# A change to a kernel

A Trainium2 kernel in raw Bass. Each change is traced through the code before it is run; then its result is given, and at the end why.

## The inputs

From the reference program:

~~~python
D_MODEL = 2048
BATCH = 1
SEQ = 512
DEPTH = 1
DEC_BATCH = 8
DEC_SEQ = 8
PAST_LEN = 2048
PAGE_SIZE = 128
ATT_HEADS = 16
ATT_HEAD_DIM = 64
D_ATT = ATT_HEADS * ATT_HEAD_DIM
Q_BLOCK = 128
D_SSM = D_MODEL
SSM_HEAD_DIM = 64
SSM_HEADS = D_SSM // SSM_HEAD_DIM
SSM_GROUPS = 8
SSM_STATE = 128
CONV_WIDTH = 4
CONV_DIM = D_SSM + 2 * SSM_GROUPS * SSM_STATE
SSD_CHUNK = 128
PEER_HEADS = 8
N_KEYS = 128
N_EXPERTS = N_KEYS * N_KEYS
PK_DIM = 256
PK_HALF = PK_DIM // 2
PK_TOPK = 16
PEER_BLOCK = 128
IN_SIZES = (D_ATT, D_ATT, D_ATT, ATT_HEADS, D_SSM, CONV_DIM, SSM_HEADS, D_MODEL, D_MODEL)
N_IN = 3 * D_ATT + ATT_HEADS + D_SSM + CONV_DIM + SSM_HEADS + 2 * D_MODEL
DEEPNORM_ALPHA = (2 * DEPTH) ** 0.25
DEEPNORM_BETA = (8 * DEPTH) ** -0.25
NORM_EPS = 1e-5
CACHE_FORGET_BIAS = 7.0
kernel_name = 'fox_mamba2_peer_hybrid_step'
~~~

The reference program's inputs, by name, type and shape:

~~~text
x_prompt: float32 [1, 512, 2048]
x_sample: float32 [8, 8, 2048]
cache_k: float32 [1, 160, 128, 16, 64]
cache_v: float32 [1, 160, 128, 16, 64]
cache_logf: float32 [1, 160, 128, 16]
state_ssm: float32 [1, 8, 32, 64, 128]
state_conv: float32 [1, 8, 3, 4096]
page_table: int32 [8, 16]
w_in: float32 [1, 2048, 13360]
b_fgate: float32 [1, 16]
conv_w: float32 [1, 4, 4096]
conv_b: float32 [1, 4096]
dt_bias: float32 [1, 32]
a_log: float32 [1, 32]
d_skip: float32 [1, 32]
ssm_norm_w: float32 [1, 2048]
w_br_att: float32 [1, 1024, 2048]
w_br_ssm: float32 [1, 2048, 2048]
w_out: float32 [1, 2048, 2048]
ln1_g: float32 [1, 2048]
ln1_b: float32 [1, 2048]
w_query: float32 [1, 2048, 2048]
sub_keys: float32 [1, 8, 2, 128, 128]
expert_u: float32 [1, 16384, 2048]
expert_v: float32 [1, 16384, 2048]
ln2_g: float32 [1, 2048]
ln2_b: float32 [1, 2048]
~~~

## The kernel

This version passes the check below. Parts that the changes do not touch are left out, as marked.

~~~python
from contextlib import ExitStack
import concourse.bass as bass
from concourse import mybir
F32 = mybir.dt.float32
F32R = mybir.dt.float32r
I32 = mybir.dt.int32
U32 = mybir.dt.uint32
ALU = mybir.AluOpType
ACT = mybir.ActivationFunctionType
AX = mybir.AxisListType.X
ds = bass.ds
P = 128
D = 2048
KT = D // P
TP, NB, TB = 512, 8, 8
TS = NB * TB
T = TP + TS
HALF = T // 2
AH, DH = 16, 64
DA = AH * DH
SH, SG, SR, SN = 32, 8, 4, 128
PAGES, PAGE = 16, 128
PH, NK, TOPK = 8, 128, 16
PICKS = PH * TOPK
# ... lines 25 to 27 left out
LOW = -3.0e38
# ... lines 29 to 31 left out
class Tools:
# ... lines 33 to 35 left out
    def pool_sem(self, name):
        return self.whole.enter_context(self.nc.semaphore(name))
    def sem(self, name):
        self.sems.append(self.ctx.enter_context(self.nc.semaphore(name)))
        return self.sems[-1]
    def run(self, stage, *args):
        self.last_ctx, self.last_sems = self.ctx, self.sems
        self.ctx, self.sems, self.held = ExitStack(), [], {}
        stage(self.nc, self, *args)
        self.last_ctx.close()
# ... lines 46 to 48 left out
    def close(self):
        with self.nc.Block() as block:
            @block.gpsimd
            def _(pool):
# ... lines 53 to 64 left out
        sb = lambda n, s, d=F32: ctx.enter_context(nc.sbuf_tensor(n, s, d))
# ... lines 66 to 76 left out
def project_and_prompt(nc, tl, io, dr, early):
# ... lines 78 to 92 left out
    with ExitStack() as ctx:
        sb = lambda n, s, d=F32: ctx.enter_context(nc.sbuf_tensor(n, s, d))
# ... lines 95 to 101 left out
        acc = ctx.enter_context(nc.psum_tensor("a_acc", [P, 8, 512], F32))
# ... lines 103 to 108 left out
        item_done = tl.sem("a_item_done")
# ... lines 110 to 170 left out
        q_out = tl.sem("d_q_out")
# ... lines 172 to 183 left out
        stage = [flat(out[:, :, :]), flat(vout[:, 0, :, :]), flat(vout[:, 1, :, :]), flat(w[:, 2:4, :])]
# ... lines 185 to 191 left out
        with nc.Block() as block:
            @block.sync
            def _(sp):
# ... lines 195 to 243 left out
            def _(pe):
# ... lines 245 to 276 left out
                def scores(r, s):
                    k, b = s // QB, s % QB
                    n = (b + 1) * P
                    if b == 0:
                        pe.wait_ge(q_out, 4 * r + k + 1)
                    if type(r) is not int or s >= 2:
                        pe.wait_ge(e_out, STEPS * r + s - 1)
                    nc.tensor.matmul(p_s[:, s % 2, 0:n], qa[:, k % 2, b * P:n], ka[:, k % 2, 0:n], start=True, stop=True).then_inc(s_out, 1)
# ... lines 285 to 330 left out
            def _(act):
# ... lines 332 to 454 left out
            def _(dve):
# ... lines 456 to 631 left out
            def _(pool):
# ... lines 633 to 689 left out
def mamba_and_samples(nc, tl, io, dr, early):
    FACN = 5 * 3 * SR
# ... lines 692 to 694 left out
    QS, VS = HQ // 4, DA // 4
    NLOAD = 16 * (1 + 4 + 1)
    CH = [(i * P, P) for i in range(4)] + [(TP, TS)]
    with ExitStack() as ctx:
        sb = lambda n, s, d=F32: ctx.enter_context(nc.sbuf_tensor(n, s, d))
# ... lines 700 to 703 left out
        tf = sb("c_tf", [P, SG, FACN])
# ... lines 705 to 745 left out
        const_in = tl.sem("c_const_in")
# ... lines 747 to 770 left out
        q_in = [tl.sem(f"e_q_in{k}") for k in range(2)]
# ... lines 772 to 774 left out
        q_out = tl.sem("e_q_out")
# ... lines 776 to 793 left out
        with nc.Block() as block:
            @block.sync
            def _(sp):
# ... lines 797 to 854 left out
            def _(pool):
# ... lines 856 to 882 left out
            def _(dve):
# ... lines 884 to 999 left out
                def outputs(b):
# ... lines 1001 to 1003 left out
                    for i in range(2):
                        tv = e_ps[:, 2, i * P:(i + 1) * P].rearrange("p (s c) -> p s c", c=QS)
# ... lines 1006 to 1057 left out
            def _(act):
# ... lines 1059 to 1100 left out
            def _(pe):
# ... lines 1102 to 1166 left out
                def scores(b, u):
                    if u == 0:
                        pe.wait_ge(sn_out, b + 1)
                        pe.wait_ge(rev_out, 1)
                    if u == 2 and b:
                        pe.wait_ge(d_out, b)
                    bank = e_ps[:, u, :]
                    for c in range(4 * u, 4 * u + 4):
                        m = PAGES * b + c
                        pe.wait_ge(k_in[m % RK], 16 * (m // RK) + 16)
                        for i in range(2):
                            for s in range(4):
                                j = 2 * s + i
                                rows = slice(QS * s, QS * s + QS)
                                last = nc.tensor.matmul(bank[rows, (c % 4) * PAGE:(c % 4 + 1) * PAGE],
                                                        qp[:, j * P + QS * s:j * P + QS * s + QS], kr[:, m % RK, j * P:(j + 1) * P],
                                                        start=(i == 0 and c % 4 == 0), stop=False, skip_group_check=True)
                        last.then_inc(k_used, 1)
                    nc.tensor.matmul(bank, sel[:, b, :], rev[:, 512 * u:512 * u + 512], start=False, stop=True,
                                     skip_group_check=True).then_inc(s_out, 1)
# ... lines 1187 to 1222 left out
                for g in range(8):
# ... lines 1224 to 1243 left out
                    values_new(g)
                    square_sums(g)
# ... lines 1246 to 1256 stand in the diff
    COLS = ((0, 2 * P), (2 * P, T))
    NX1 = COLS[1][1] - COLS[1][0]
    with ExitStack() as ctx:
        place = lambda c, n, s, d=F32: c.enter_context(nc.sbuf_tensor(n, s, d))
        sb = lambda n, s: place(ctx, n, s)
# ... lines 1262 to 1267 stand in the diff
        xal = place(ctx, "f_xal", [P, KA, T], F32R)
        xah = place(ctx, "f_xah", [P, KA, T], F32R)
        xs, = over(("f_xs", [P, KT, T]))
        x1hA, = over(("f_x1hA", [P, KT, 2 * P], F32R))
        rr, x1T = over(("f_rr", [P, 5, D]), ("f_x1T", [P, KT, T]))
        _, x1l = over(("f_rr_below", [P, 5, D]), ("f_x1l", [P, KT, T], F32R))
# ... lines 1274 to 1286 left out
        acc = ctx.enter_context(nc.psum_tensor("f_acc", [P, 8, 512], F32))
        junk = (x1T[:, :, 2 * P:3 * P], junkB)
# ... lines 1289 to 1293 left out
        const_in = tl.sem("f_const_in")
# ... lines 1295 to 1298 left out
        item_done = tl.sem("f_item_done")
# ... lines 1300 to 1318 left out
        q_out = tl.sem("f_q_out")
# ... lines 1320 to 1325 stand in the diff
        def unit(g, c, i):
# ... lines 1327 to 1332 stand in the diff
            def _(sp):
                def load_item(i):
                    if i >= RW:
                        sp.wait_ge(item_done, i - RW + 1)
                    if i < M2:
                        src = io["w_ba"][2 * i:2 * i + 2].rearrange("a p k c -> p a (k c)")
                        dst = w[:, i % RW, :].rearrange("p (a n) -> p a n", a=2)
                    elif i < O1:
                        src, dst = io["w_bs"][i - M2].rearrange("p k c -> p (k c)"), w[:, i % RW, :]
                    elif i < Q1:
                        g, c, q = out_of(i)
                        src = io["w_out"][:, 4 * q:4 * q + 4, c * 512:c * 512 + 512]
                        dst = w[:, i % RW, :].rearrange("p (k n) -> p k n", n=512)
                    else:
                        src, dst = io["w_query"][(i - Q1) % NTL].rearrange("p k n -> p (k n)"), w[:, i % RW, :]
                    sp.dma_start(dst, src).then_inc(w_in[i % RW], 16)
                def load_gate(s):
                    if s >= 4:
                        sp.wait_ge(mixed, s - 3)
                    sp.dma_start(gate[:, s % 4, :], dr["uT"][(GA0 if s < NTL else GS0) + s % NTL]).then_inc(gate_in[s % 4], 16)
# ... lines 1353 to 1364 left out
                sp.dma_start(ident[:, :], io["ident"]).then_inc(const_in, 16)
                for i in range(RW, ITEMS):
                    load_item(i)
                    if i <= M2:
                        load_gate(2 * i - 2)
# ... lines 1370 to 1375 stand in the diff
                            sp.dma_start(gb[:, b, :], io[name].to_broadcast([P, D])).then_inc(gb_in, 16)
            @block.tensor
            def _(pe):
# ... lines 1379 to 1382 left out
                def merge(step, i, half, ks, hi, lo):
                    if step >= 4:
                        pe.wait_ge(mixed, step - 3)
# ... lines 1386 to 1407 left out
                def out_piece(i):
# ... lines 1409 to 1416 left out
                    for jj, j in enumerate(GROUPS[g]):
                        n = rows_of(j)
                        for kk in range(4):
                            k = 4 * q + kk
                            hi, lo = mixH[:, k, j * P:j * P + n], mixL[:, k, j * P:j * P + n]
# ... lines 1422 to 1425 left out
                    last.then_inc(item_done, 1)
                def query(i):
                    m = i - Q1
                    g = m // NTL
                    lo, hi = COLS[g]
                    if m < 2:
                        pe.wait_ge(summed, (17, 20)[m])
                    if m >= 4:
                        pe.wait_ge(q_out, m - 3)
                    if m == 0:
                        pe.wait_ge(x1_split, 2)
                    if m == NTL:
                        pe.wait_ge(x1_split, 5)
                    for k in range(KT):
                        a, b = wh[:, i % 2, k * P:(k + 1) * P], wl[:, i % RW, k * P:(k + 1) * P]
# ... lines 1441 to 1446 stand in the diff
                        merge(2 * i, i, 0, KA, xah, xal)
                        merge(2 * i + 1, i, 1, KA, xah, xal).then_inc(item_done, 1)
                    elif i < O1:
                        merge(NTL + i - M2, i, 0, KT, xsh, xsl).then_inc(item_done, 1)
                    elif i < Q1:
                        if i == O1:
                            pe.wait_ge(const_in, 16)
                        out_piece(i)
                    else:
# ... lines 1456 to 1461 stand in the diff
                    act.wait_ge(w_in[i % RW], 16 * (i // RW) + 16)
                    if i >= 2:
                        act.wait_ge(item_done, i - 1)
                    for h in range(2):
                        nc.scalar.copy(wh[:, i % 2, h * W // 2:(h + 1) * W // 2], w[:, i % RW, h * W // 2:(h + 1) * W // 2]).then_inc(wh_out, 1)
                def split_xa(q):
                    act.wait_ge(xa_in[q], 16)
                    nc.scalar.copy(xah[:, 2 * q:2 * q + 2, :], xa[:, 2 * q:2 * q + 2, :]).then_inc(xh_out, 1)
                def split_xs(q):
                    act.wait_ge(xs_in[q], 16)
                    nc.scalar.copy(xsh[:, 4 * q:4 * q + 4, :], xs[:, 4 * q:4 * q + 4, :]).then_inc(xh_out, 1)
# ... lines 1473 to 1475 left out
                def mix_hi(n):
                    act.wait_ge(mixed, NTL + n + 1)
                    nc.scalar.copy(mixH[:, n, :], mixT[:, n, :]).then_inc(mixh_out, 1)
# ... lines 1479 to 1494 left out
                def copy_turned(m):
# ... lines 1496 to 1498 left out
                    nc.scalar.copy(x1T[:, 4 * q:4 * q + 4, j * P:j * P + n],
                                   acc[:, 6 + m % 2, :].rearrange("p (a c) -> p a c", c=P)[:, :, 0:n]).then_inc(copied, 1)
                def x1_hi_first(half):
                    act.wait_ge(tok_stored, 32)
                    act.wait_ge(copied, 8)
                    nc.scalar.copy(x1h[0][:, 8 * half:8 * half + 8, :], x1T[:, 8 * half:8 * half + 8, 0:2 * P]).then_inc(x1h_out, 1)
                def x1_hi(j):
                    n = rows_of(j)
                    act.wait_ge(copied, 4 * j + 4)
                    nc.scalar.copy(x1h[1][:, :, (j - 2) * P:(j - 2) * P + n], x1T[:, :, j * P:j * P + n]).then_inc(x1h_out, 1)
                def copy_query(m):
                    lo, hi = COLS[m // NTL]
# ... lines 1511 to 1517 stand in the diff
                    split_xa(q)
                for i in range(ITEMS):
                    if Q1 < i:
                        copy_query(i - Q1 - 1)
# ... lines 1522 to 1545 left out
                    if Q1 <= i < Q1 + 3:
                        square(2 + i - Q1)
                    if i == Q1 + 3:
                        for j in GROUPS[1]:
                            root(j)
                    if Q1 + 4 <= i < Q1 + 7:
# ... lines 1552 to 1557 stand in the diff
                v = nc.vector
                halves = lambda x: x.rearrange("p (h c) -> p h c", h=2)
                def split(i):
                    for h in range(2):
                        dve.wait_ge(wh_out, 2 * i + h + 1)
                        part = slice(h * W // 2, (h + 1) * W // 2)
                        last = v.tensor_tensor(wl[:, i % RW, part], w[:, i % RW, part], wh[:, i % 2, part], ALU.subtract)
                    last.then_inc(w_split, 1)
                def split_xa(q):
                    dve.wait_ge(xh_out, q + 1)
                    k = slice(2 * q, 2 * q + 2)
                    v.tensor_tensor(xal[:, k, :], xa[:, k, :], xah[:, k, :], ALU.subtract).then_inc(xl_out, 1)
                def split_xs(q):
                    dve.wait_ge(xh_out, 4 + q + 1)
                    k = slice(4 * q, 4 * q + 4)
                    v.tensor_tensor(xsl[:, k, :], xs[:, k, :], xsh[:, k, :], ALU.subtract).then_inc(xl_out, 1)
                def mixing(s, i):
                    n = s % NTL
                    src = acc[:, 2 * (s % 4):2 * (s % 4) + 2, 0:HALF]
                    dve.wait_ge(gate_out, s + 1)
                    dve.wait_ge(item_done, i + 1)
# ... lines 1579 to 1588 left out
                def add_residual(g, c, i, item):
# ... lines 1590 to 1596 left out
                    part = rr[0:n, j, c * 512:c * 512 + 512]
# ... lines 1598 to 1623 left out
                def x1_lo_first(half):
# ... lines 1625 to 1627 left out
                    dve.wait_ge(x1h_out, half + 1)
                    v.tensor_tensor(x1l[:, k, 0:2 * P], x1T[:, k, 0:2 * P], x1h[0][:, k, :], ALU.subtract).then_inc(x1_split, 1)
                def x1_lo(j):
                    n = rows_of(j)
                    dve.wait_ge(turned_stored[j], 16)
# ... lines 1633 to 1638 stand in the diff
                    split_xa(q)
                for i in range(ITEMS):
# ... lines 1641 to 1645 left out
                    elif O1 < i <= Q1 and out_of(i - 1)[2] == 3:
                        g, c, _ = out_of(i - 1)
# ... lines 1648 to 1674 left out
                    if i == Q1 + 3:
                        for j in GROUPS[1]:
                            rstd(j)
                    if Q1 + 4 <= i < Q1 + 10:
                        u = i - Q1 - 4
# ... lines 1680 to 1685 stand in the diff
                def store_tile(j):
                    n = rows_of(j)
                    pool.wait_ge(normed, j + 1)
                    pool.dma_start(dr["x1"][j * P:j * P + n, :], rr[0:n, j, :]).then_inc(tok_stored, 16)
# ... lines 1690 to 1694 left out
                def store_query(m):
                    lo, hi = COLS[m // NTL]
                    pool.wait_ge(q_out, m + 1)
                    pool.dma_start(dr["qT"][m % NTL, :, lo:hi], qo[:, m % 4, 0:hi - lo]).then_inc(q_stored[m % 4], 16)
                pool.wait_ge(item_done, O1)
# ... lines 1700 to 1706 left out
                for m in range(NTL):
# ... lines 1708 to 1710 left out
                    if m in (9, 11, 13):
                        store_turned((2, 3, 4)[(9, 11, 13).index(m)])
                for m in range(NTL, 2 * NTL):
                    store_query(m)
                pool.wait_ge(tok_stored, 80)
                for j in range(5):
# ... lines 1717 to 1723 stand in the diff
    ORDER = (0, 4, 1, 2, 3)
# ... lines 1725 to 1735 left out
    SCORES_AT = {1: 1, 2: 3, 3: 6, 4: 11}
# ... lines 1737 to 1740 left out
    with ExitStack() as ctx:
        sb = lambda n, s, d=F32: ctx.enter_context(nc.sbuf_tensor(n, s, d))
# ... lines 1743 to 1750 stand in the diff
        gl = sb("i_gl", [P, 2, 2, NV], F32R)
        tv, ti, tf, bv, bi, ba, bf, ex, ef = over(
            ("i_tv", [P, S, TOPK], F32), ("i_ti", [P, S, TOPK], U32), ("i_tf", [P, S, TOPK], F32), ("i_bv", [P, PH, TOPK], F32),
# ... lines 1754 to 1768 stand in the diff
        vl = sb("i_vl", [P, 2, D], F32R)
        ut = sb("i_ut", [P, RU, KT * P])
# ... lines 1771 to 1777 stand in the diff
        acc = ps[:, 4:8, :].rearrange("p a n -> p (a n)")
        rest = {0: x1[:, 0, :], 4: x1[:, 1, :], 3: x1[:, 0, :], 1: x1[:, 1, :], 2: qt.rearrange("p a b -> p (a b)")}
        sums = {0: acc, 4: acc, 3: sum3[:, :], 1: ps[:, 0:4, :].rearrange("p a n -> p (a n)"), 2: acc}
        const_in = tl.sem("i_const_in")
        gb_in = tl.sem("i_gb_in")
        q_in = tl.sem("i_q_in")
        scored = tl.sem("i_scored")
        s_copied = tl.sem("i_s_copied")
        routed = tl.sem("i_routed")
        best = tl.sem("i_best")
# ... lines 1788 to 1794 stand in the diff
        h_out = tl.sem("i_h_out")
# ... lines 1796 to 1829 left out
        w_flat = dr["Wd"].rearrange("g p r n -> (g p r n)").unsqueeze(1)
        v_rows = io["expert_v"].rearrange("(g p r) d -> g r p d", p=P, r=2)
        adds_by = lambda e: 0 if e < 6 else min(PICKS, (e - 5) * 9 // 8)
        gelu_at = [5] + [4 + 16 * u * 8 // 9 for u in range(1, 8)]
# ... lines 1834 to 1857 stand in the diff
                        sp.wait_ge(gl_out, n - 1)
# ... lines 1859 to 1869 left out
                    sp.dma_start(dr["y"][j * P:j * P + n, :], rest[j][0:n, :]).then_inc(y_out, 16)
# ... lines 1871 to 1877 stand in the diff
                            gate_tiles(0)
# ... lines 1879 to 1882 left out
                for half in range(2):
                    sp.dma_start(x1[half * TS:half * TS + TS, 1, :], dr["x1"][TP:T, :]).then_inc(x1_in[1], 16)
# ... lines 1885 to 1894 left out
                for i, name in enumerate(("ln2_g", "ln2_b")):
                    sp.dma_start(gb[:, i, :], io[name].to_broadcast([P, D])).then_inc(gb_in, 16)
# ... lines 1897 to 1903 left out
                for e in range(4, NE):
# ... lines 1905 to 1909 left out
                    if e == 18:
                        sp.wait_ge(y_out, 16)
                        sp.dma_start(rest[LATE], dr["x1"][LATE * P:LATE * P + P, :]).then_inc(x1_in[0], 16)
                    if e == 22:
                        sp.wait_ge(joined, 1)
                        sp.dma_start(rest[2], dr["x1"][2 * P:3 * P, :]).then_inc(x1_last, 16)
                        store_y(4)
                    if e == 26:
                        sp.wait_ge(y_out, 32)
                        sp.dma_start(rest[1], dr["x1"][P:2 * P, :]).then_inc(x1_in[1], 16)
# ... lines 1920 to 1923 left out
            def _(pe):
# ... lines 1925 to 1936 stand in the diff
                        last.then_inc(scored, 1)
                def dense(lo, hi):
                    for e in range(8 * lo, 8 * hi):
# ... lines 1940 to 1946 left out
                        last.then_inc(e_done, 1)
# ... lines 1948 to 1954 stand in the diff
                    pe.wait_ge(vl_out, e + 1)
                    for i in range(2):
# ... lines 1957 to 1963 left out
                        if e == NE - 1:
# ... lines 1965 to 1971 stand in the diff
                    if p < 5:
                        scores(p)
# ... lines 1974 to 1976 left out
            def _(act):
# ... lines 1978 to 1991 stand in the diff
                    act.wait_ge(e_done, e + 1 + 4)
                    if e >= 4:
                        act.wait_ge(h_stored[m], 16 * (e // 4))
                    nc.scalar.copy(ho[:, m, :], p_h[:, e % 2, 0:ND]).then_inc(h_out, 1)
                    act.wait_ge(h_out, e + 1 + 2)
                    act.dma_start(dr["Ha"][e // 2, :, e % 2, :], ho[:, m, :]).then_inc(h_stored[m], 16)
                def gelus(u):
                    a, b = UN * u, UN * u + UN
                    act.wait_ge(pick_in[u % 2], 256 * (u // 2 + 1))
                    nc.scalar.activation(cf[:, SLOT[LATE], a:b], hs[:, SLOT[LATE], a:b], ACT.Gelu).then_inc(gelu_out, 1)
# ... lines 2002 to 2004 left out
                def gate_hi(n):
# ... lines 2006 to 2008 left out
                    nc.scalar.copy(gh[:, n % 2, :, :], hb[:, n % 2, :, :]).then_inc(gh_out, 1)
                def v_hi(e):
# ... lines 2011 to 2013 left out
                    nc.scalar.copy(vh[:, e % 2, :], ut[:, (e + 2) % RV, :]).then_inc(vh_out, 1)
                def square(j):
                    n, p = rows_of(j), done[j]
                    act.wait_ge(mean_out, p + 1)
                    for q in range(4):
                        act.drain()
                        last = nc.scalar.activation(junk[0:n, :], rest[j][0:n, 512 * q:512 * q + 512], ACT.Square,
                                                    bias=st[0:n, j, 1:2], accum_out=st[0:n, j, 2 + q:3 + q])
                    last.then_inc(squares, 1)
                def root(j):
# ... lines 2024 to 2030 stand in the diff
                            gate(p)
                        if p and SCORES_AT[p] == r:
                            copy_scores(p)
                    if r == 7:
                        act.wait_ge(u_dots, 1)
                        nc.scalar.activation(cf[:, SLOT[0], :], hs[:, SLOT[0], :], ACT.Gelu).then_inc(gelu_out, 1)
                    if r == 12:
                        act.wait_ge(u_dots, 2)
                        nc.scalar.activation(cf[:, SLOT[4], 0:HP], hs[:, SLOT[4], 0:HP], ACT.Gelu).then_inc(gelu_out, 1)
# ... lines 2040 to 2077 left out
            def _(dve):
# ... lines 2079 to 2096 left out
                def one_half(n, half):
                    four = [n, PH, TOPK, TOPK]
                    eq = s1[0:n, :, :].rearrange("p (h k) (a b) -> p h (k a) b", k=2, b=TOPK)
# ... lines 2100 to 2109 left out
                    tfh = tf[0:n, :, :].rearrange("p (h k) a -> p h k a", k=2)[:, :, half, :]
                    v.tensor_tensor(eq, eq, tfh.unsqueeze(2).to_broadcast(four), ALU.mult)
                    dve.drain()
                    v.tensor_reduce(ex[0:n, half, :], eq.rearrange("p h k a -> p (h k) a"), AX, ALU.add)
                    dve.drain()
                def route(p, part):
                    j, n = ORDER[p], rows_of(ORDER[p])
# ... lines 2117 to 2126 stand in the diff
                        cand = s1[0:n, :, :].rearrange("p (h k) (a b) -> p h (k a) b", k=2, b=TOPK)
                        v.tensor_tensor(cand, halves[:, :, 0, :].unsqueeze(3).to_broadcast(four),
                                        halves[:, :, 1, :].unsqueeze(2).to_broadcast(four), ALU.add)
                        dve.drain()
                    wide = lambda i: s1[0:n, 2 * i:2 * i + 2, :].rearrange("p a b -> p (a b)")
                    if part == 2:
                        top16(n, wide, 0, 4, bv, bi)
                    if part == 3:
# ... lines 2135 to 2142 stand in the diff
                        v.scalar_tensor_tensor(ef[0:n, :], ex[0:n, 0, :], float(NK), ex[0:n, 1, :], ALU.mult, ALU.add)
                        dve.drain()
                        v.tensor_copy(ei[0:n, j, :], ef[0:n, :])
                        if j in DENSE:
                            v.tensor_copy(ed[:, DENSE.index(j), :], ef[:, :])
                        if p >= 2:
                            v.tensor_scalar(hx[0:n, j, :], ef[0:n, :], float(ND if j == LATE else NV), tcol[0:n, j - 1:j], ALU.mult, ALU.add)
                        dve.drain().then_inc(routed, 1)
                    if part == 6:
                        dve.wait_ge(gate_e, p + 1)
                        v.tensor_reduce(sm[0:n, 0, :], gv, AX, ALU.add)
                        dve.drain()
                        v.reciprocal(sm[0:n, 1, :], sm[0:n, 0, :])
                        dve.drain()
                        v.tensor_tensor(gv, gv, sm[0:n, 1, :].unsqueeze(2).to_broadcast([n, PH, TOPK]), ALU.mult)
                        dve.drain().then_inc(gates_out, 1)
                def residual(j, count):
                    dve.wait_ge(x1_in[place[j]], count)
# ... lines 2161 to 2245 left out
                def hooks(c):
                    for first, i in SUMS_AT.items():
                        if first <= c < first + PH:
                            sum_gates(i, c - first)
                    for first, p in ROUTE_AT.items():
                        if first <= c < first + 6:
# ... lines 2252 to 2259 stand in the diff
                        dot(0, 8 * c + k, 8 * c + k)
# ... lines 2261 to 2321 left out
            def _(pool):
# ... lines 2323 to 2329 left out
                def scatter(s):
                    i, k = s // PICKS, s % PICKS
                    if k % TOPK == 0:
                        pool.wait_ge(gates_summed, s // TOPK + 1)
# ... lines 2334 to 2337 left out
                def scatters_by(m):
                    return 0 if m < 144 else PICKS * (m - 143) // 88 if m < 232 else min(2 * PICKS, PICKS + m - 231)
                def scatters(m):
# ... lines 2341 to 2347 stand in the diff
                pool.dma_start(ei[TS:P, 4, 0:HP], ei[0:TS, 4, HP:PICKS]).then_inc(moved, 16)
                pool.dma_start(gt[TS:P, 4, 0:HP], gt[0:TS, 4, HP:PICKS]).then_inc(moved, 16)
# ... lines 2350 to 2353 left out
                for k in range(PICKS):
                    gather(first_v[0] + k, io["expert_v"], ei[:, 0, k:k + 1])
                    scatters(first_v[0] + k)
# ... lines 2357 to 2363 stand in the diff
                    pick(k)
                for k in range(R):
                    gather(first_v[LATE] + k, io["expert_v"], ei[:, LATE, k:k + 1])
                for k in range(PICKS):
# ... lines 2368 to 2376 left out
def build(nc, io, dr):
    dr = dict(dr)
# ... lines 2379 to 2381 left out
    tl = Tools(nc, whole)
    with ExitStack() as both:
# ... lines 2384 to 2391 stand in the diff
    import numpy as np
    import concourse.bacc as bacc
    from concourse import mybir as mb
    from concourse.bass_utils import run_bass_kernel_spmd as run
# ... lines 2396 to 2407 left out
    pairs = lambda w: w.reshape(SG, 2, P).transpose(0, 2, 1)
# ... lines 2409 to 2454 left out
    io = {n: nc.dram_tensor("in_" + n, w.shape, mb.dt.from_np(w.dtype), kind="ExternalInput").ap() for n, w in arrays.items()}
    dr = {n: nc.dram_tensor("out_" + n, s, F32, kind="ExternalOutput").ap() for n, s in OUTS.items()}
# ... lines 2457 to 2471 left out
~~~

## The check

Each version is built for the chip and then run in the instruction-level simulator with its race detector on. The run must end, and the outputs must be finite and agree with the reference within bounds. A version can fail by a data race, a semaphore race, a deadlock, NaN or inf, wrong values, a read of memory that it has not written, or a refusal by the build. The simulator fills memory that was never written with NaN and refuses most reads of bytes that still belong to an earlier tile.

## Change 1, to the kernel above

~~~diff
--- before.py
+++ after.py
@@ -1246,11 +1246,14 @@
                     turn_out(g)
                     if g < 7:
                         new_scores(g + 1)
-def front(nc, tl, io, dr):
+class Kept:
+    pass
+def front(nc, tl, io, dr, kept):
     NTL = D // P
     KA = DA // P
     W = KT * P
     RW = 3
+    S = 2 * PH
     M1, M2, O1, Q1 = 0, NTL // 2, NTL // 2 + NTL, NTL // 2 + 3 * NTL
     ITEMS = Q1 + 2 * NTL
     GROUPS = ((0, 1), (2, 3, 4))
@@ -1262,6 +1265,12 @@
         def over(*named):
             with ExitStack() as c:
                 return [place(c, *one) for one in named]
+        (_, qt, sk, s1, tv, ti, tf, bv, bi, ba, bf, ex, ef, _, ei, gt, iota) = over(
+            ("f_skip", [P, 1280]), ("f_qt", [P, S, P]), ("f_sk", [P, S, NK]), ("f_s1", [P, S, NK]),
+            ("f_tv", [P, S, TOPK]), ("f_ti", [P, S, TOPK], U32), ("f_tf", [P, S, TOPK]), ("f_bv", [P, PH, TOPK]),
+            ("f_bi", [P, PH, TOPK], U32), ("f_ba", [P, PH, TOPK], U32), ("f_bf", [P, 2, PH, TOPK]), ("f_ex", [P, 2, PICKS]),
+            ("f_ef", [P, PICKS]), ("f_skip2", [P, 256]), ("f_ei", [P, 5, PICKS], I32), ("f_gt", [P, 5, PICKS]), ("f_iota", [P, TOPK]))
+        kept.sk, kept.ei, kept.gt, kept.iota = sk, ei, gt, iota
         xa, = over(("f_xa", [P, KA, T]))
         qo, = over(("f_qo", [P, 4, NX1]))
         mixH, = over(("f_mixH", [P, KT, T], F32R))
@@ -1320,6 +1329,10 @@
         q_stored = [tl.pool_sem(f"f_q_stored{k}") for k in range(4)]
         tok_stored = tl.pool_sem("f_tok_stored")
         turned_stored = [tl.pool_sem(f"f_turned_stored{j}") for j in range(5)]
+        keys_in = tl.sem("f_keys_in")
+        iota_in = tl.sem("f_iota_in")
+        scored = tl.sem("f_scored")
+        s_copied = tl.sem("f_s_copied")
         rows_of = lambda j: TT[j][1]
         def out_bank(g, c, i):
             return 2 * (c % 2) + i if g == 0 else ((4, 5, 0), (1, 2, 3))[c % 2][i]
@@ -1327,6 +1340,8 @@
             return (0 if g == 0 else 8) + c * len(GROUPS[g]) + i
         out_of = lambda i: ((i - O1) // 16, (i - O1) // 4 % 4, (i - O1) % 4)
         TURN_AT = {i: [i - (O1 + 20)] for i in range(O1 + 20, O1 + 28)}
+        SCORES_AT = (Q1 + NTL - 2, Q1 + NTL + 1)
+        ROUTE_FROM = Q1 + NTL + 1
         TURN_AT.update({Q1 + 7 + u: [8 + 2 * u, 9 + 2 * u] for u in range(6)})
         with nc.Block() as block:
             @block.sync
@@ -1370,6 +1385,12 @@
                         load_gate(2 * i - 1)
                     elif i <= O1:
                         load_gate(NTL + i - 1 - M2)
+                    if i == Q1 + 4:
+                        sp.wait_ge(item_done, Q1)
+                        sp.dma_start(sk[:, :, :], io["keysT"]).then_inc(keys_in, 16)
+                    if i == Q1 + NTL + 4:
+                        sp.wait_ge(item_done, Q1 + NTL)
+                        sp.dma_start(iota[:, :], io["iota16"]).then_inc(iota_in, 16)
                     if i == O1 + 3:
                         sp.wait_ge(mixed, 2 * NTL)
                         for b, name in enumerate(("ln1_g", "ln1_b")):
@@ -1441,6 +1462,16 @@
                         xh, xl = x1h[g][:, k, :], x1l[:, k, lo:hi]
                         last = three(acc[:, m % 4, 0:hi - lo], ((a, xh), (a, xl), (b, xh)), k, 0, KT - 1)
                     last.then_inc(item_done, 1)
+                def scores(half):
+                    pe.wait_ge(q_out, 8 * half + 8)
+                    if half == 0:
+                        pe.wait_ge(keys_in, 16)
+                    else:
+                        pe.wait_ge(s_copied, 1)
+                    for h in range(8):
+                        last = nc.tensor.matmul(acc[:, 4 + h // 4, (h % 4) * NK:(h % 4 + 1) * NK], qt[:, 8 * half + h, :],
+                                                sk[:, 8 * half + h, :], start=True, stop=True)
+                    last.then_inc(scored, 1)
                 for i in range(ITEMS):
                     pe.wait_ge(w_split, i + 1)
                     if i < M2:
@@ -1456,6 +1487,8 @@
                         query(i)
                     for m in TURN_AT.get(i, ()):
                         turn(m)
+                    if i in SCORES_AT:
+                        scores(SCORES_AT.index(i))
             @block.scalar
             def _(act):
                 def split(i):
@@ -1511,7 +1544,14 @@
                     act.wait_ge(item_done, Q1 + m + 1)
                     if m >= 4:
                         act.wait_ge(q_stored[m % 4], 16 * (m // 4))
-                    nc.scalar.copy(qo[:, m % 4, 0:hi - lo], acc[:, m % 4, 0:hi - lo]).then_inc(q_out, 1)
+                    if m < NTL:
+                        nc.scalar.copy(qt[:, m, :], acc[:, m % 4, 0:P])
+                    nc.scalar.copy(qo[:, m % 4, 0:hi - lo], acc[:, m % 4, 0:hi - lo])
+                    act.drain().then_inc(q_out, 1)
+                def copy_scores(half):
+                    act.wait_ge(scored, half + 1)
+                    nc.scalar.copy(s1[:, 8 * half:8 * half + 8, :].rearrange("p a b -> p (a b)"),
+                                   acc[:, 4:6, :].rearrange("p a n -> p (a n)")).then_inc(s_copied, 1)
                 split_xa(0)
                 split(0)
                 for q in range(1, 4):
@@ -1552,6 +1592,8 @@
                         scale(2 + i - Q1 - 4)
                     if i in (Q1 + 9, Q1 + 11, Q1 + 13):
                         x1_hi(2 + (i - Q1 - 9) // 2)
+                    if i - 1 in SCORES_AT:
+                        copy_scores(SCORES_AT.index(i - 1))
                 copy_query(2 * NTL - 1)
             @block.vector
             def _(dve):
@@ -1633,6 +1675,66 @@
                     dve.wait_ge(x1h_out, j + 1)
                     v.tensor_tensor(x1l[:, :, j * P:j * P + n], x1T[:, :, j * P:j * P + n], x1h[1][:, :, (j - 2) * P:(j - 2) * P + n],
                                     ALU.subtract).then_inc(x1_split, 1)
+                def top(step, src, lo, hi, vals, idx):
+                    for i in range(lo, hi):
+                        if step == 0:
+                            v.max(vals[:, i, 0:8], src(i))
+                        if step == 1:
+                            v.max_index(idx[:, i, 0:8], vals[:, i, 0:8], src(i))
+                        if step == 2:
+                            v.match_replace(src(i), vals[:, i, 0:8], src(i), LOW)
+                        if step == 3:
+                            v.max(vals[:, i, 8:16], src(i))
+                        if step == 4:
+                            v.max_index(idx[:, i, 8:16], vals[:, i, 8:16], src(i))
+                    dve.drain()
+                def numbers(half, step):
+                    four = [P, PH, TOPK, TOPK]
+                    eq = s1[:, :, :].rearrange("p (h k) (a b) -> p h (k a) b", k=2, b=TOPK)
+                    if step == 0:
+                        v.tensor_scalar(ba[:, :, :], bi[:, :, :], (4, 15)[half], None, (ALU.logical_shift_right, ALU.bitwise_and)[half])
+                        dve.drain()
+                        v.tensor_copy(bf[:, half, :, :], ba[:, :, :])
+                        dve.drain()
+                        v.tensor_tensor(eq, iota[:, :].unsqueeze(1).unsqueeze(1).to_broadcast(four),
+                                        bf[:, half, :, :].unsqueeze(3).to_broadcast(four), ALU.is_equal)
+                    if step == 1:
+                        tfh = tf[:, :, :].rearrange("p (h k) a -> p h k a", k=2)[:, :, half, :]
+                        v.tensor_tensor(eq, eq, tfh.unsqueeze(2).to_broadcast(four), ALU.mult)
+                        dve.drain()
+                        v.tensor_reduce(ex[:, half, :], eq.rearrange("p h k a -> p (h k) a"), AX, ALU.add)
+                    dve.drain()
+                def route_first(piece):
+                    four = [P, PH, TOPK, TOPK]
+                    head = lambda i: s1[:, i, :]
+                    wide = lambda i: s1[:, 2 * i:2 * i + 2, :].rearrange("p a b -> p (a b)")
+                    if piece < 6:
+                        half, part = piece // 3, piece % 3
+                        if part == 0:
+                            dve.wait_ge(s_copied, half + 1)
+                        for step in ((0, 1), (2, 3), (4,))[part]:
+                            top(step, head, 8 * half, 8 * half + 8, tv, ti)
+                    if piece == 5:
+                        v.tensor_copy(tf[:, :, :], ti[:, :, :])
+                        pairs = tv[:, :, :].rearrange("p (h k) a -> p h k a", k=2)
+                        v.tensor_tensor(s1[:, :, :].rearrange("p (h k) (a b) -> p h (k a) b", k=2, b=TOPK),
+                                        pairs[:, :, 0, :].unsqueeze(3).to_broadcast(four),
+                                        pairs[:, :, 1, :].unsqueeze(2).to_broadcast(four), ALU.add)
+                        dve.drain()
+                    for step, lo in (((0, 0), (1, 0), (2, 0)), ((3, 0), (4, 0), (0, 4)), ((1, 4), (2, 4), (3, 4)), ((4, 4),)
+                                     )[piece - 6] if 6 <= piece < 10 else ():
+                        top(step, wide, lo, lo + 4, bv, bi)
+                    if piece == 9:
+                        dve.wait_ge(item_done, Q1 + NTL)
+                        dve.wait_ge(iota_in, 16)
+                        v.tensor_tensor(gt[:, 0, :].rearrange("p (h k) -> p h k", h=PH), bv[:, :, :],
+                                        bv[:, :, 0:1].to_broadcast([P, PH, TOPK]), ALU.subtract)
+                    if 9 <= piece < 13:
+                        numbers((piece - 9) // 2, (piece - 9) % 2)
+                    if piece == 13:
+                        v.scalar_tensor_tensor(ef[:, :], ex[:, 0, :], float(NK), ex[:, 1, :], ALU.mult, ALU.add)
+                        dve.drain()
+                        v.tensor_copy(ei[:, 0, :], ef[:, :])
                 split_xa(0)
                 split(0)
                 for q in range(1, 4):
@@ -1680,6 +1782,8 @@
                         (weight, bias)[u % 2](2 + u // 2)
                     if i in (Q1 + 11, Q1 + 13, Q1 + 15):
                         x1_lo(2 + (i - Q1 - 11) // 2)
+                    if 0 <= i - ROUTE_FROM < 14:
+                        route_first(i - ROUTE_FROM)
             @block.gpsimd
             def _(pool):
                 tl.clear_last(pool)
@@ -1717,7 +1821,7 @@
                     pool.wait_ge(turned_stored[j], 16)
                 for k in range(4):
                     pool.wait_ge(q_stored[k], 16 * 8)
-def peer(nc, tl, io, dr):
+def peer(nc, tl, io, dr, kept):
     S = 2 * PH
     R = 8
     UN = 16
@@ -1743,8 +1847,11 @@
         def over(*named):
             with ExitStack() as c:
                 return [c.enter_context(nc.sbuf_tensor(n, sh, d)) for n, sh, d in named]
+        hs = sb("i_hs", [P, 3, PICKS])
+        cf = sb("i_cf", [P, 3, PICKS])
+        junk = sb("i_junk", [P, 512])
         qt = sb("i_qt", [P, S, P])
-        sk, s1 = over(("i_sk", [P, S, NK], F32), ("i_s1", [P, S, NK], F32))
+        _, s1 = over(("i_sk_room", [P, S, NK], F32), ("i_s1", [P, S, NK], F32))
         hb = sb("i_hb", [P, 2, 2, NV])
         wb = sb("i_wb", [P, 2, 2, NV])
         gh = sb("i_gh", [P, 2, 2, NV], F32R)
@@ -1754,15 +1861,12 @@
             ("i_bi", [P, PH, TOPK], U32), ("i_ba", [P, PH, TOPK], U32), ("i_bf", [P, 2, PH, TOPK], F32), ("i_ex", [P, 2, PICKS], F32),
             ("i_ef", [P, PICKS], F32))
         sum3 = sb("i_sum3", [P, D])
-        ei = sb("i_ei", [P, 5, PICKS], I32)
+        sb("i_kept_room", [P, 10 * PICKS + TOPK])
+        sk, ei, gt, iota = kept.sk, kept.ei, kept.gt, kept.iota
         hx = sb("i_hx", [P, 5, PICKS], I32)
-        gt = sb("i_gt", [P, 5, PICKS])
         ed = sb("i_ed", [P, 2, PICKS])
         gd = sb("i_gd", [P, 2, PICKS])
-        hs = sb("i_hs", [P, 3, PICKS])
-        cf = sb("i_cf", [P, 3, PICKS])
         sm = sb("i_sm", [P, 2, PH])
-        iota = sb("i_iota", [P, TOPK])
         tcol = sb("i_tcol", [P, 3])
         xT, ho = over(("i_xT", [P, KT, ND], F32), ("i_ho", [P, 4, ND], F32))
         vh = sb("i_vh", [P, 2, D], F32R)
@@ -1771,7 +1875,6 @@
         gb = ut[:, RU - 2:RU, :]
         row = sb("i_row", [P, R, D])
         x1 = sb("i_x1", [P, 2, D])
-        junk = sb("i_junk", [P, 512])
         st = sb("i_st", [P, 5, 10])
         ps = ctx.enter_context(nc.psum_tensor("i_ps", [P, 8, 512], F32))
         p_s, p_h = ps[:, 0:2, :], ps[:, 2:4, :]
@@ -1788,7 +1891,6 @@
         gate_e = tl.sem("i_gate_e")
         gates_out = tl.sem("i_gates_out")
         x1_in = [tl.sem(f"i_x1_in{k}") for k in range(2)]
-        q_first = [tl.sem(f"i_q_first{k}") for k in range(2)]
         xT_in = [tl.sem(f"i_xT_in{k}") for k in range(4)]
         ut_in = [tl.sem(f"i_ut_in{k}") for k in range(RU)]
         e_done = tl.sem("i_e_done")
@@ -1834,24 +1936,20 @@
         with nc.Block() as block:
             @block.sync
             def _(sp):
-                for half in range(2):
-                    ks = slice(8 * half, 8 * half + 8)
-                    sp.dma_start(qt[:, ks, :], dr["qT"][ks, :, 0:P].rearrange("k p n -> p k n")).then_inc(q_first[half], 16)
-                    sp.dma_start(sk[:, ks, :], io["keysT"][:, ks, :]).then_inc(q_first[half], 16)
+                sp.dma_start(x1[:, 0, :], dr["x1"][0:P, :]).then_inc(x1_in[0], 16)
                 for e in range(2):
                     sp.dma_start(ut[:, e, :], io["u_tiles"][e].rearrange("p k n -> p (k n)")).then_inc(ut_in[e], 16)
                     if e == 0:
                         for q in range(4):
                             ks = slice(4 * q, 4 * q + 4)
                             sp.dma_start(xT[:, ks, :], dr["x1T"][ks, :, P:4 * P].rearrange("k p n -> p k n")).then_inc(xT_in[q], 16)
-                sp.dma_start(iota[:, :], io["iota16"]).then_inc(const_in, 16)
                 sp.dma_start(tcol[:, :], io["tcol"]).then_inc(const_in, 16)
-                sp.dma_start(x1[:, 0, :], dr["x1"][0:P, :]).then_inc(x1_in[0], 16)
                 for e in range(2, RU):
                     sp.dma_start(ut[:, e, :], io["u_tiles"][e].rearrange("p k n -> p (k n)")).then_inc(ut_in[e], 16)
                 def keys(p):
                     j, n = ORDER[p], rows_of(ORDER[p])
-                    sp.wait_ge(scored, 2 * p)
+                    if p > 1:
+                        sp.wait_ge(scored, 2 * p - 2)
                     sp.dma_start(qt[:, :, 0:n], dr["qT"][:, :, j * P:j * P + n].rearrange("k p n -> p k n")).then_inc(q_in, 16)
                 def gate_tiles(n):
                     if n >= 2:
@@ -1871,7 +1969,7 @@
                 def tiles(lo, hi):
                     for e in range(max(8 * lo, RU), 8 * hi):
                         if e == NE - 6:
-                            sp.wait_ge(routed, 5)
+                            sp.wait_ge(routed, 4)
                             sp.wait_ge(placed, 16 * 2 * PICKS)
                             for m in range(4):
                                 sp.wait_ge(h_stored[m], 16)
@@ -1925,12 +2023,10 @@
                 pe.sem_inc(e_done, 4)
                 def scores(p):
                     n = rows_of(ORDER[p])
-                    if p:
-                        pe.wait_ge(q_in, 16 * p)
+                    pe.wait_ge(q_in, 16 * p)
                     for half in range(2):
-                        if p == 0:
-                            pe.wait_ge(q_first[half], 32)
-                        pe.wait_ge(s_copied, 2 * p + half)
+                        if p > 1 or half:
+                            pe.wait_ge(s_copied, 2 * p - 2 + half)
                         for i in range(8):
                             last = nc.tensor.matmul(p_s[0:n, i // 4, (i % 4) * NK:(i % 4 + 1) * NK], qt[:, 8 * half + i, 0:n],
                                                     sk[:, 8 * half + i, :], start=True, stop=True)
@@ -1948,7 +2044,7 @@
                 def dense_v(e):
                     n, r = e // 2, e % 2
                     if e == 0:
-                        pe.wait_ge(s_copied, 10)
+                        pe.wait_ge(s_copied, 8)
                         pe.wait_ge(h_out, NE + 2)
                     if r == 0:
                         pe.wait_ge(gl_out, n + 1)
@@ -1965,7 +2061,6 @@
                             last.then_inc(tile_done, 1)
                     if e < NE - 1:
                         last.then_inc(v_done, 1)
-                scores(0)
                 edges = [0] + [SCORES_AT[p] for p in range(1, 5)] + [16]
                 for p in range(1, 6):
                     dense(edges[p - 1], edges[p])
@@ -1978,14 +2073,16 @@
                 act.sem_inc(h_out, 2)
                 def copy_scores(p):
                     n = rows_of(ORDER[p])
-                    act.wait_ge(routed, p)
+                    if p > 1:
+                        act.wait_ge(routed, p - 1)
                     for half in range(2):
-                        act.wait_ge(scored, 2 * p + half + 1)
+                        act.wait_ge(scored, 2 * p - 2 + half + 1)
                         nc.scalar.copy(s1[0:n, 8 * half:8 * half + 8, :].rearrange("p a b -> p (a b)"),
                                        p_s[0:n, :, :].rearrange("p a n -> p (a n)")).then_inc(s_copied, 1)
                 def gate(p):
                     j, n = ORDER[p], rows_of(ORDER[p])
-                    act.wait_ge(best, p + 1)
+                    if p:
+                        act.wait_ge(best, p)
                     nc.scalar.activation(gt[0:n, j, :], gt[0:n, j, :], ACT.Exp).then_inc(gate_e, 1)
                 def evict(e):
                     m = e % 4
@@ -2024,7 +2121,6 @@
                     n, p = rows_of(j), done[j]
                     act.wait_ge(var_out, p + 1)
                     nc.scalar.activation(st[0:n, j, 8:9], st[0:n, j, 7:8], ACT.Sqrt).then_inc(root_out, 1)
-                copy_scores(0)
                 for r in range(16):
                     for p in range(5):
                         if GATE_AT[p] == r:
@@ -2117,10 +2213,10 @@
                     four = [n, PH, TOPK, TOPK]
                     gv = gt[0:n, j, :].rearrange("p (h k) -> p h k", h=PH)
                     if part == 0:
-                        dve.wait_ge(s_copied, 2 * p + 1)
+                        dve.wait_ge(s_copied, 2 * p - 1)
                         top16(n, lambda i: s1[0:n, i, :], 0, 8, tv, ti)
                     if part == 1:
-                        dve.wait_ge(s_copied, 2 * p + 2)
+                        dve.wait_ge(s_copied, 2 * p)
                         top16(n, lambda i: s1[0:n, i, :], 8, 16, tv, ti)
                         v.tensor_copy(tf[0:n, :, :], ti[0:n, :, :])
                         halves = tv[0:n, :, :].rearrange("p (h k) a -> p h k a", k=2)
@@ -2135,8 +2231,8 @@
                         top16(n, wide, 4, 8, bv, bi)
                         v.tensor_tensor(gv, bv[0:n, :, :], bv[0:n, :, 0:1].to_broadcast([n, PH, TOPK]), ALU.subtract).then_inc(best, 1)
                     if part == 4:
-                        if p == 0:
-                            dve.wait_ge(const_in, 32)
+                        if p == 1:
+                            dve.wait_ge(const_in, 16)
                         one_half(n, 0)
                     if part == 5:
                         one_half(n, 1)
@@ -2252,8 +2348,6 @@
                             route(p, c - first)
                     if c in GATES_AT:
                         route(GATES_AT[c], 6)
-                for part in range(6):
-                    route(0, part)
                 residual(0, 16)
                 for c in range(16):
                     for k in range(8):
@@ -2341,7 +2435,6 @@
                     for s in range(scatters_by(m - 1), scatters_by(m)):
                         scatter(s)
                 tl.clear_last(pool)
-                pool.wait_ge(routed, 1)
                 for k in range(PICKS):
                     gather(k, io["expert_u"], ei[:, 0, k:k + 1])
                 pool.wait_ge(gates_out, 2)
@@ -2357,7 +2450,7 @@
                 for k in range(HP):
                     gather(first_v[4] + k, io["expert_v"], ei[:, 4, k:k + 1])
                     scatters(first_v[4] + k)
-                pool.wait_ge(routed, 5)
+                pool.wait_ge(routed, 4)
                 for m in range(4):
                     pool.wait_ge(h_stored[m], 16 * (NE // 4))
                 for k in range(UN):
@@ -2384,8 +2477,9 @@
         early = Early(nc, tl, both)
         for stage in (project_and_prompt, mamba_and_samples):
             tl.run(stage, io, dr, early)
+    kept = Kept()
     for stage in (front, peer):
-        tl.run(stage, io, dr)
+        tl.run(stage, io, dr, kept)
     tl.close()
     whole.close()
 def kernel(**inputs):
~~~

### Trace

1. Hunks in order.
- `front` gains `kept`, `S`, and an `over(...)` group holding `qt, sk, s1, tv .. ef, ei, gt, iota`.
- New semaphores are `keys_in`, `iota_in`, `scored` and `s_copied`, with `SCORES_AT` and `ROUTE_FROM`.
- SP gains two DMAs (keys, iota).
- PE gains `scores(half)` into acc banks 4 and 5.
- ACT: `copy_query` writes `qt` and `qo`, then `act.drain().then_inc(q_out, 1)`. `copy_scores` writes `s1`.
- DVE gains `route_first`, pieces 0 to 13.
- `peer`: `hs`, `cf`, `junk` move to the front, `i_sk_room` and `i_kept_room` are added, and `sk, ei, gt, iota` come from `kept`.
- `peer`: `q_first`, `scores(0)`, `copy_scores(0)` and the loop of `route(0, part)` over parts 0 to 5 are removed. Counts on `scored`, `s_copied`, `routed`, `best` and `const_in` are lowered. The x1 load moves earlier.
- `build` passes `kept`.

2. Do the kept addresses agree? `over` places its list in sequence and then frees it. Front, in bytes from the base: skip 5120; qt 5120–13312; sk 13312–21504; s1 21504–29696; tv, ti, tf to 32768; bv, bi, ba to 34304; bf to 35328; ex to 36352; ef to 36864; skip2 to 37888; ei to 40448; gt to 43008; iota to 43072. Peer: hs 1536 + cf 1536 + junk 2048 = 5120; qt to 13312; sk_room 13312–21504; s1 to 29696, then freed. hb, wb, gh, gl restart at 13312 and take 16·NV bytes each. The value of NV is left out. `dense_v` runs `for i in range(2)` and `sums` gives tiles 1 and 2 one accumulator each, which indicates NV=256, so they take 16384 and end at 29696. The tv group is freed, sum3 runs 29696–37888, and kept_room starts at 37888 with 1296·4 = 5184 bytes = ei+gt+iota. The addresses agree, and the peer space total is unchanged.

3. What do the new front buffers overlay? xal runs 0–18432 and xah 18432–36864; mixH is 0–36864 and qo 0–5120. x1hA is 36864–53248 and rr tile 0 is 36864–45056. So qt to ef lie on mixH, while ei, gt and iota lie on x1hA and rr tile 0. On PE, mixH is read only by `out_piece`, i < Q1. The keys DMA follows `sp.wait_ge(item_done, Q1)`, and the first qt write follows `item_done` ≥ Q1+1. Both close for mixH. `x1h[1]`, `mixL` and `junkB` are placed in left-out lines, so an overlap with them cannot be settled here.

4. Are ei, gt and iota written while x1hA is live? With NTL=16, group 0 queries end at item_done Q1+16. SP waits for exactly that before iota, and DVE waits for it at piece 9 before gt. ei is written later, at piece 13. The rr tile 0 store is ordered by ACT's `tok_stored, 32` before x1hA is written, then x1h_out, x1_split and the queries. rr tiles 2 to 4 begin at 53248. Closed.

5. PE scores. At i=Q1+14, half 0 waits for q_out 8 and keys_in 16. SP issued the keys at i=Q1+4. Banks 4 and 5 were last used by group 1 `out_bank`; `summed` 17 and 20 (8+12 pieces) are waited for at m=0 and 1, so they are evacuated. Queries use banks 0–3 and turns 6–7. At i=Q1+17, half 1 waits for q_out 16 and s_copied 1. ACT issues copy_query(15) in iteration Q1+16 and copy_scores(0) in Q1+15, neither needing PE beyond item Q1+15. No cycle.

6. Several `start=True` matmuls share a bank. The Trainium skill's PSUM page says start clears bits, not data; each group here is one matmul on its own 128 columns, so no partial sum is lost. The ACT read of banks 4:6 follows `scored`, and the next PE write follows s_copied 1.

7. `q_out` still rises by one per m. Does the drain cover both copies? The PSUM page says an increment on a drain waits for the engine to go idle. Both reads of acc bank m%4 and the qo write have finished before PE or Pool proceed. Closed.

8. DVE pieces: first i=Q1+17 (piece 0, s_copied 1), then Q1+20 (piece 3, s_copied 2, produced in ACT iteration Q1+18), last Q1+30 (piece 13), below ITEMS = Q1+32. Half 0 work touches s1[:,0:8] while ACT writes s1[:,8:16], which is disjoint. Each `top` ends with a drain, so max → max_index → match_replace → max → max_index are ordered. Half 1's step 4 drains before `pairs` and the s1 overwrite.

9. Wide lists: piece 6 does 0,1,2 for heads 0–3; piece 7 does 3,4 and then 0 for heads 4–7; piece 8 does 1,2,3; piece 9 does 4. All five steps run on all eight heads. The numbers pieces are 9 (0,0), 10 (0,1), 11 (1,0), 12 (1,1). eq overwrites s1 after the drained last max_index. Indices are shift by 4 and mask 15, matching (k a) and b of the 256 candidates. The bf copy drains before is_equal, ex drains before ef, and ef before ei.

10. iota: SP reaches i=Q1+20 with item_done Q1+18. DVE needs it at Q1+26, having already split the items SP needs. No cycle.

11. Is the last DVE write, ei, complete before Pool's gathers now that `routed, 1` is removed? It has no increment. Front and peer are separate `nc.Block`s, and the barrier at the block end is not printed. Peer allocations already reuse front's bytes across that boundary. The closing behaviour is unseen, so this remains a modest risk.

12. Peer counts. scores(1) half 0 has no s_copied wait and banks are fresh; half 1 waits for 1; scores(2) waits for 2 and 3; scores(4) waits for 6 and 7; dense_v waits for 8 = 4·2. q_in is 16·p with keys(1) first. keys(2) waits for scored 2, which is scores(1). copy_scores(1) waits for scored 1 and 2, and copy_scores(2) also for routed 1. route waits for 2p−1 and 2p. Final routed is 4. best: gate(1) waits for 1, gate(4) for 4. gate_e still counts five, including p=0, so `gate_e, p + 1` holds. All agree.

13. const_in now receives only the tcol DMA, 16, and the wait at p==1 is 16. tcol is read from p ≥ 2. Any other const_in wait would be in left-out lines; none is printed.

14. gate(0) reads gt tile 0, written at front piece 9 under the kept name. sk stays intact until hb and wb overwrite it, as before, behind the late waits. The moved hs, cf and junk sit on qo, whose stores Pool awaits with `q_stored[k], 16 * 8`. Closed.

15. Semaphore total: four are added in front and two removed in peer; the full count is left out.

16. Forecast: no printed line gives a fault. The riskiest new access is gt/iota over x1hA, closed by `dve.wait_ge(item_done, Q1 + NTL)` and the SP twin. Residual risks are the unseen placements of `x1h[1]` and `junkB` against qt/sk, and the block boundary for ei. The expectation is a pass.

Verdict before the run: it passes the check (chance of passing: 77 in 100).

### Result

The version passed the check. It also gave the right result on a Trainium2 chip.

## Why change 1 passed

A near version read memory that it had not written, or went out of bounds:

~~~text
RuntimeError: Attempt to read data for sbuf tensor i_ei (id: 141) accessed memory that's potentially conflicting with
  - f_ei (line 1261, 
~~~

From that version to this one:

~~~diff
--- before.py
+++ after.py
@@ -1247,5 +1247,7 @@
                     if g < 7:
                         new_scores(g + 1)
-def front(nc, tl, io, dr):
+class Kept:
+    pass
+def front(nc, tl, io, dr, kept):
     NTL = D // P
     KA = DA // P
@@ -1269,4 +1271,5 @@
             ("f_bi", [P, PH, TOPK], U32), ("f_ba", [P, PH, TOPK], U32), ("f_bf", [P, 2, PH, TOPK]), ("f_ex", [P, 2, PICKS]),
             ("f_ef", [P, PICKS]), ("f_skip2", [P, 256]), ("f_ei", [P, 5, PICKS], I32), ("f_gt", [P, 5, PICKS]), ("f_iota", [P, TOPK]))
+        kept.sk, kept.ei, kept.gt, kept.iota = sk, ei, gt, iota
         xa, = over(("f_xa", [P, KA, T]))
         qo, = over(("f_qo", [P, 4, NX1]))
@@ -1819,5 +1822,5 @@
                 for k in range(4):
                     pool.wait_ge(q_stored[k], 16 * 8)
-def peer(nc, tl, io, dr):
+def peer(nc, tl, io, dr, kept):
     S = 2 * PH
     R = 8
@@ -1849,5 +1852,5 @@
         junk = sb("i_junk", [P, 512])
         qt = sb("i_qt", [P, S, P])
-        sk, s1 = over(("i_sk", [P, S, NK], F32), ("i_s1", [P, S, NK], F32))
+        _, s1 = over(("i_sk_room", [P, S, NK], F32), ("i_s1", [P, S, NK], F32))
         hb = sb("i_hb", [P, 2, 2, NV])
         wb = sb("i_wb", [P, 2, 2, NV])
@@ -1859,7 +1862,6 @@
             ("i_ef", [P, PICKS], F32))
         sum3 = sb("i_sum3", [P, D])
-        ei = sb("i_ei", [P, 5, PICKS], I32)
-        gt = sb("i_gt", [P, 5, PICKS])
-        iota = sb("i_iota", [P, TOPK])
+        sb("i_kept_room", [P, 10 * PICKS + TOPK])
+        sk, ei, gt, iota = kept.sk, kept.ei, kept.gt, kept.iota
         hx = sb("i_hx", [P, 5, PICKS], I32)
         ed = sb("i_ed", [P, 2, PICKS])
@@ -2476,6 +2478,7 @@
         for stage in (project_and_prompt, mamba_and_samples):
             tl.run(stage, io, dr, early)
+    kept = Kept()
     for stage in (front, peer):
-        tl.run(stage, io, dr)
+        tl.run(stage, io, dr, kept)
     tl.close()
     whole.close()
~~~

The easiest place to break is the hand-over between stages. `front` writes the first tile's routing into `f_ei` and `f_gt`, and `peer` gathers with it without recomputing it.

Two things keep this right. `sk, ei, gt, iota = kept.sk, kept.ei, kept.gt, kept.iota` makes `peer` read the same tensors that were written. `sb("i_kept_room", [P, 10 * PICKS + TOPK])` keeps `peer`'s other buffers off the bytes of ei, gt and iota. `i_sk_room` only places `s1` behind sk: it is freed at once by `over`, and `hb` and `wb` later take sk's bytes. The room is 1296·4 = 5184 bytes, which is 2560 + 2560 + 64 for ei, gt and iota. With NV = 256 (inferred, not printed) it starts at 37888, exactly where `f_ei` starts.

The near version allocated `ei = sb("i_ei", ...)` at that place instead. Its message names a read of `i_ei` that meets bytes of `f_ei`. So the address agreed and the name did not. The reader is likely Pool's `gather(k, io["expert_u"], ei[:, 0, k:k + 1])`, since the message does not name it. The deciding rule is the check's own: most reads, through another tensor, of bytes that still belong to an earlier tile are refused.

The bytes at that address would be the routed indices, so harm on a chip is unlikely for the near version (not run on a chip). In `front`, `dve.wait_ge(item_done, Q1 + NTL)` and SP's same wait keep gt and iota off live `x1hA`.

The trace in hindsight. Steps 2 and 14 decided it: the layouts agree, and gt is read "under the kept name". The trace did not single out the name hand-over, which the near version shows to be the sharpest risk; it ranked gt and iota over `x1hA` first. Step 2 rested on an inferred NV. Step 3 left the places of `x1h[1]`, `mixL` and `junkB` open, and step 11 left the block boundary open. Step 14 leaned on unseen loads of `hb` and `wb`, and step 15 on an unseen semaphore total. The pass settles these for the checker; the right result on the chip shows no harm in that run.

To carry over. When a kernel keeps SBUF data from one stage for the next, check both that the later stage reads it through the tensor that wrote it and that no other buffer is written on those bytes while they are still needed; most reads of that data at an equal address under a new name are refused by this checker.
